# A change to a kernel

A Trainium2 kernel in raw Bass. Each change is traced through the code before it is run; then its result is given, and at the end why.

## The inputs

From the reference program:

~~~python
D_MODEL = 1024
BATCH = 1
SEQ = 128
DEPTH = 2
DEC_BATCH = 1
DEC_SEQ = 512
PAST_LEN = 128
GRID_W = 64
N_AB_LAYERS = (DEPTH + 1) // 2
N_CD_LAYERS = DEPTH // 2
MIX_WIDTH = D_MODEL
HEAD_DIM = 64
ROPE_THETA = 10000.0
RMS_EPS = 1e-6
Q_BLOCK = 128
CONV_W = 4
CONV_LEFT = 2
CONV_RIGHT = CONV_W - 1 - CONV_LEFT
LRU_WIDTH = MIX_WIDTH // 2
LRU_BLOCKS = 8
LRU_BW = LRU_WIDTH // LRU_BLOCKS
LRU_C = 8.0
DIFF_HEADS = (MIX_WIDTH // 2) // (2 * HEAD_DIM)
DIFF_QK = DIFF_HEADS * 2 * HEAD_DIM
DIFF_V = DIFF_HEADS * 2 * HEAD_DIM
IN_AB = 2 * LRU_WIDTH + 2 * DIFF_QK + DIFF_V
DELTA_HEADS = 4
DELTA_DK = (MIX_WIDTH // 2) // DELTA_HEADS
DELTA_DV = DELTA_DK
DELTA_WIDTH = DELTA_HEADS * DELTA_DV
DELTA_CONV_CH = 2 * DELTA_HEADS * DELTA_DK + DELTA_WIDTH
DELTA_CHUNK = 64
GQA_HEADS = (MIX_WIDTH // 2) // HEAD_DIM
GQA_KV_HEADS = 2
GQA_GROUP = GQA_HEADS // GQA_KV_HEADS
GQA_WIDTH = GQA_HEADS * HEAD_DIM
N_EXPERTS = 16
EC_CAPACITY_FACTOR = 2
EXPERT_FF = D_MODEL // 2
~~~

The reference program's inputs, by name, type and shape:

~~~text
x_prompt: float32 [1, 128, 1024]
x_sample: float32 [1, 512, 1024]
state_lru: float32 [1, 1, 2, 512]
cache_diff_k: float32 [1, 1, 128, 4, 2, 64]
cache_diff_v: float32 [1, 1, 128, 4, 128]
state_delta: float32 [1, 1, 2, 4, 128, 128]
cache_gqa_k: float32 [1, 1, 128, 2, 64]
cache_gqa_v: float32 [1, 1, 128, 2, 64]
c: float32 [1, 1024]
c_ctx: float32 [1024]
norm1_g: float32 [2, 1024]
norm2_g: float32 [2, 1024]
w_mod: float32 [2, 1024, 6144]
b_mod: float32 [2, 6144]
w_in_ab: float32 [1, 1024, 2560]
lru_conv_w: float32 [1, 4, 512]
lru_conv_b: float32 [1, 512]
lru_wa: float32 [1, 2, 8, 64, 64]
lru_ba: float32 [1, 2, 512]
lru_wi: float32 [1, 2, 8, 64, 64]
lru_bi: float32 [1, 2, 512]
lru_lam: float32 [1, 2, 512]
diff_q_gain: float32 [1, 64]
diff_k_gain: float32 [1, 64]
diff_lam: float32 [1, 4, 64]
diff_sub_gain: float32 [1, 128]
w_in_cd: float32 [1, 1024, 2832]
delta_conv_w: float32 [1, 4, 1536]
delta_a_log: float32 [1, 2, 4]
delta_dt_bias: float32 [1, 2, 4]
delta_norm_g: float32 [1, 128]
gqa_q_gain: float32 [1, 64]
gqa_k_gain: float32 [1, 64]
w_out: float32 [2, 1024, 1024]
router_w: float32 [2, 1024, 16]
exp_w1: float32 [2, 16, 1024, 512]
exp_w3: float32 [2, 16, 1024, 512]
exp_w2: float32 [2, 16, 512, 1024]
~~~

## The kernel

This version passes the check below. Parts that the changes do not touch are left out, as marked.

~~~python
from contextlib import ExitStack
import concourse.bass as bass
from concourse import mybir
F32 = mybir.dt.float32
U32 = mybir.dt.uint32
ACT = mybir.ActivationFunctionType
ALU = mybir.AluOpType
AX_X = mybir.AxisListType.X
P = 128
D = 1024
KD = D // P
NS, NP = 512, 128
T = NS + NP
NT = T // P
ST = NS // P
# ... lines 16 to 30 left out
class Units:
    def __init__(self, n=4):
        self.uses = [0] * n
        self.of = {}
        self.next = 0
    def add(self, name, pair=None):
# ... lines 37 to 39 left out
        self.uses[pair] += 1
        self.of[name] = (pair, self.uses[pair])
# ... lines 42 to 49 left out
def build(nc, io, outs):
    with ExitStack() as ctx:
        def sb(name, shape, dt=F32):
            return ctx.enter_context(nc.sbuf_tensor(name, shape, dt))
        sems = {}
        def S(name):
            if name not in sems:
                sems[name] = ctx.enter_context(nc.semaphore("s_" + name))
            return sems[name]
        PSUM = ctx.enter_context(nc.psum_tensor("pairs", [P, 4, 1024], F32))
        pair_full = [S(f"pair_full{i}") for i in range(4)]
        pair_free = [S(f"pair_free{i}") for i in range(4)]
        units = Units()
# ... lines 63 to 80 left out
        sm = sb("sm", [P, 640])
# ... lines 82 to 98 left out
        rows = ar(0, NT, D)
# ... lines 100 to 116 left out
        sps = sm[:, 200:208]
# ... lines 118 to 122 left out
        def take(pe, name, pair=None):
            pair, n = units.add(name, pair)
            if n > 1:
                pe.wait_ge(pair_free[pair], n - 1)
            return PSUM[:, pair, :]
        def finish(ins, name):
            ins.then_inc(pair_full[units.of[name][0]], 1)
        def filled(eng, name):
            pair, n = units.of[name]
            eng.wait_ge(pair_full[pair], n)
            return PSUM[:, pair, :]
        def release(ins, name):
            ins.then_inc(pair_free[units.of[name][0]], 1)
        def emptied(eng, name):
            pair, n = units.of[name]
            eng.wait_ge(pair_free[pair], n)
# ... lines 139 to 141 left out
        bank_of = lambda b: PSUM[:, b // 2, 512 * (b % 2):512 * (b % 2) + 512]
        def b_take(pe, name, b):
# ... lines 144 to 146 left out
            return bank_of(b)
        def b_finish(ins, name):
            ins.then_inc(bank_full[banks.of[name][0]], 1)
        def b_filled(eng, name):
            b, n = banks.of[name]
            eng.wait_ge(bank_full[b], n)
            return bank_of(b)
# ... lines 154 to 209 left out
        def setup_dma(act):
# ... lines 211 to 215 left out
            for t in range(ST):
                act.dma_start(rows[:, t, :], io["x_sample"][0, t * P:t * P + P, :]).then_inc(q, 16)
            act.dma_start(rows[:, ST, :], io["x_prompt"][0]).then_inc(q, 16)
# ... lines 219 to 236 left out
        def setup_gates_dma(act):
            q = S("late_here")
            for r in range(2):
                for i, w in enumerate(("lru_wa", "lru_wi")):
                    for half in range(2):
                        src = io[w][0, r].rearrange("(t h) c d -> h c t d", h=2)[half]
                        act.dma_start(wg[64 * half:64 * half + 64, 2 * r + i, :, 64 * half:64 * half + 64],
                                      src).then_inc(q, 16)
        LATE_ALL = 16 * (19 + 8)
        def setup_pe(pe):
            pe.wait_ge(S("cols_here"), 16 * 3)
            ps = take(pe, "cols")
            pe.transpose(ps[:, 0:P], ar(6000, 128), ident)
            finish(pe.transpose(ps[:, 512:628], ar(6200, 128)[0:116, :], ident[0:116, 0:116]), "cols")
# ... lines 251 to 253 left out
        def keep_busy(pe, ps, n):
            for _ in range(n):
                pe.matmul(ps[:, 0:512], ident, cst[:, 0:4, :].rearrange("p a b -> p (a b)"), start=True, stop=True)
        def flip_in_pe(pe, tag):
            for k in range(KD):
                ps = take(pe, (tag, k))
                for t in range(NT):
                    last = pe.transpose(ps[:, t * P:t * P + P], rows[:, t, k * P:k * P + P], ident)
                finish(last, (tag, k))
# ... lines 263 to 269 left out
        def softplus_act(act, step, x, e):
            step(act.activation(e, x, ACT.Abs))
            return act.activation(e, e, ACT.Exp, scale=-1.0)
# ... lines 273 to 294 left out
        def setup_late_act(act, step):
# ... lines 296 to 298 left out
            act.activation(sps[:, 2:4], sps[:, 0:2], ACT.Exp).then_inc(S("lam_exp"), 1)
# ... lines 300 to 307 left out
        def setup_late_dve(v, step):
# ... lines 309 to 319 left out
            v.tensor_reduce(sps[:, 0:2], ar(6400, 2, 64), AX_X, ALU.add).then_inc(S("lam_dot"), 1)
            v.wait_ge(S("lam_exp"), 1)
            step(v.tensor_tensor(sps[:, 4:5], sps[:, 3:4], sps[:, 2:3], ALU.subtract))
            step(v.tensor_scalar(nlam, sps[:, 4:5], -LAM_INIT, None, ALU.add))
# ... lines 324 to 334 left out
        def mod_rows_pe(pe, i, pair=None):
# ... lines 336 to 340 left out
            ps = take(pe, u, pair)
# ... lines 342 to 346 left out
            finish(last, u)
            chunk_last[c] = u
        def mod_turn_pe(pe, i, pair=None):
            emptied(pe, ("mod_rows", i))
            u = ("mod", i)
            ps = take(pe, u, pair)
            for f in range(4):
                last = pe.transpose(ps[:, f * P:f * P + P], mrow[i % 2][:, f * P:f * P + P], ident)
            finish(last, u)
# ... lines 356 to 360 left out
        def late_mod_rows(pe, i, j):
# ... lines 362 to 365 left out
            w, ps = chunk(all_mods[i]), bank_of(7)
# ... lines 367 to 430 left out
        def norm_pe(pe, l, n):
            u = ("nrm", l, n)
            ps = take(pe, u)
            if n:
                keep_busy(pe, ps, 2)
            pe.wait_ge(S("sq_add"), ADDS[l, n] + KD - 1)
            pe.matmul(ps[:, 0:NS], ones, ssum[:, 0:NS], start=True, stop=True)
            finish(pe.matmul(ps[:, NS:T], ones, ssum[:, NS:T], start=True, stop=True), u)
# ... lines 439 to 479 left out
        def proj_T_pe(pe, l, c):
            w = arrived(pe, ("in", l, c, 0))
            for f in range(4):
                u = ("pT", l, c, f)
                ps = take(pe, u)
                lhs = lambda k: w[:, k, f * P:f * P + P]
                if l == 0 and c == 0 and f == 0:
# ... lines 487 to 490 left out
                    finish(last, u)
                    continue
                mmk(pe, ps[:, 0:NS], lhs, lambda k: hT[:, k, 0:NS])
                finish(mmk(pe, ps[:, NS:T], lhs, lambda k: hT[:, k, NS:T]), u)
            chunk_last["in", l, c, 0] = u
        def proj_R_pe(pe, l, c):
            w = arrived(pe, ("in", l, c, 0))
            n = chunk_src(("in", l, c, 0))[1]
            for tp in range(3):
                u = ("pR", l, c, tp)
                ps = take(pe, u)
                if l == 1 and c == 4 and tp == 0:
                    keep_busy(pe, ps, 6)
# ... lines 504 to 508 left out
                    finish(last, u)
# ... lines 510 to 513 left out
                finish(last, u)
# ... lines 515 to 548 left out
        def conv_dve(v, step, out, src, w, b):
# ... lines 550 to 553 left out
            for tap in range(1, 4):
                ins = v.scalar_tensor_tensor(out=out, in0=src[:, tap:tap + UW], scalar=w(tap), in1=out,
# ... lines 556 to 559 left out
        def lru_pe(pe):
            pe.wait_ge(S("late_here"), LATE_ALL)
            for ct in range(4):
                pe.wait_ge(S("u_ready"), ct + 1)
                for q in range(4):
                    u = ("gate", ct, q)
                    ps = take(pe, u)
                    pe.matmul(ps[:, 0:NS], wg[:, q, ct, :], uT[:, ct, 0:NS], start=True, stop=True)
                    finish(pe.matmul(ps[:, NS:UW], wg[:, q, ct, :], uT[:, ct, NS:UW], start=True, stop=True), u)
# ... lines 569 to 574 left out
        def lru_act(act, step):
            act.wait_ge(S("qk_rows"), 1)
            for i in range(9):
                if i < 8:
# ... lines 579 to 590 left out
                    step(act.activation(a, tr, ACT.Exp, scale=hs[:, c8:c8 + 1], bias=hs[:, c8:c8 + 1]))
# ... lines 592 to 610 left out
        def lru_dve(v, step):
            filled(v, ("pR", 0, 4, 2))
            v.wait_ge(S("u_ready"), 4)
            for i in range(9):
# ... lines 615 to 622 left out
                if i >= 1:
# ... lines 624 to 630 left out
                    r = slice(None, None, 1 if d == 0 else -1)
# ... lines 632 to 638 left out
                    if d == 1:
# ... lines 640 to 643 left out
                        ins = v.tensor_tensor(hT[:, ct, :], hT[:, ct, :], ga[:, ct, :], ALU.mult)
# ... lines 645 to 669 left out
        aT = [ar(8192 + 640 * i, T) for i in range(2)]
        osb = qkv[:, :, 0:512]
        ITS = [(t, h) for t in range(NT) for h in range(4)]
# ... lines 673 to 698 left out
        def o_apply(v, step, x, rs, gain, gate_rows=None):
            x4 = x.rearrange("p (h d) -> p h d", d=P)
            step(v.tensor_tensor(x4, x4, rs.unsqueeze(2).broadcast_to((P, 4, P)), ALU.mult))
            ins = v.tensor_tensor(x4, x4, gain.unsqueeze(1).broadcast_to((P, 4, P)), ALU.mult)
            if gate_rows is not None:
                step(ins)
                ins = v.tensor_tensor(x, x, gate_rows, ALU.mult)
# ... lines 706 to 713 left out
        def diff_act(act, step):
# ... lines 715 to 717 left out
            def exps(i, c):
                n = T if ITS[i][0] < ST else P
                act.wait_ge(S("d_max"), 2 * i + c + 1)
                if i >= 2:
                    filled(act, ("daT", i - 2))
                u = ("ds", i, c)
                release(act.activation(pb[i % 2][:, c, 0:n], filled(act, u)[:, 0:n], ACT.Exp,
# ... lines 725 to 729 left out
            def turned(i):
                n = T if ITS[i][0] < ST else P
                u = ("daT", i)
                if i >= 2:
                    filled(act, ("do", i - 2))
                release(copy(act, aT[i % 2][:, 0:n], filled(act, u)[:, 0:n]), u)
            for i in range(len(ITS) + 4):
                if i < len(ITS):
                    exps(i, 0)
                if 0 <= i - 2 < len(ITS):
                    turned(i - 2)
                if i < len(ITS):
# ... lines 742 to 752 left out
            emptied(act, ("do", len(ITS) - 1))
# ... lines 754 to 767 left out
                mark(v).then_inc(S("qk_rows"), 1)
        def diff_dve(v, step):
            v.wait_ge(S("y_first"), 4)
            for tp in range(3):
                emptied(v, ("pR", 0, 4, tp))
            for h in range(4):
                release(v.tensor_copy(qT[:, h, :], filled(v, ("qT", h))[:, 0:T]), ("qT", h))
            def maxes(i, c):
                n = T if ITS[i][0] < ST else P
                if i >= 4:
                    emptied(v, ("ds", i - 4, 1))
                v.tensor_reduce(nmax(i, c), filled(v, ("ds", i, c))[:, 0:n], AX_X, ALU.max, negate=True)\
                    .then_inc(S("d_max"), 1)
            def combine(i):
                n = T if ITS[i][0] < ST else P
                emptied(v, ("ds", i, 0))
                emptied(v, ("ds", i, 1))
                step(v.reciprocal(rsum(i, 0, 2), psum_of(i, 0, 2)))
                step(v.scalar_tensor_tensor(out=ratio(i), in0=rsum(i, 1), scalar=nlam, in1=psum_of(i),
                                            op0=ALU.mult, op1=ALU.mult))
                v.scalar_tensor_tensor(out=pb[i % 2][:, 0, 0:n], in0=pb[i % 2][:, 1, 0:n], scalar=ratio(i),
                                       in1=pb[i % 2][:, 0, 0:n], op0=ALU.mult, op1=ALU.add).then_inc(S("d_comb"), 1)
            def rows_out(i):
                t, h = ITS[i]
                release(v.tensor_scalar(osb[:, t, h * P:h * P + P], filled(v, ("do", i))[:, 0:P], rsum(i), None,
                                        ALU.mult), ("do", i))
            for i in range(len(ITS) + 4):
                if 0 <= i - 4 < len(ITS):
                    rows_out(i - 4)
                if i < len(ITS):
                    maxes(i, 0)
                if i - 2 in MOD_AT:
                    late_mod_dve(v, step, MOD_AT[i - 2])
                if 0 <= i - 1 < len(ITS):
                    combine(i - 1)
                if i < len(ITS):
                    maxes(i, 1)
                if i >= 9 and i % 4 == 1:
                    t = i // 4 - 2
                    o_sum(v, t + 1, oscr, t)
            v.wait_ge(S("o_root"), 1)
            step(v.reciprocal(ssq[:, 0:16], ssq[:, 0:16]))
            o_apply(v, step, osb[:, 0, :], ssq[:, 0:4], dsg)
            o_apply(v, step, osb[:, 1, :], ssq[:, 4:8], dsg)
            o_sum(v, NT, oscr, ST)
            for t in (2, 3):
                o_apply(v, step, osb[:, t, :], ssq[:, 4 * t:4 * t + 4], dsg)
            v.wait_ge(S("o_root"), 2)
            step(v.reciprocal(ssq[:, 16:20], ssq[:, 16:20]))
            o_apply(v, step, osb[:, ST, :], ssq[:, 16:20], dsg)
        def diff_pe(pe):
            for tp in range(3):
                emptied(pe, ("pR", 0, 4, tp))
            pe.wait_ge(S("qk_rows"), 1)
            pe.wait_ge(S("late_here"), LATE_ALL)
            for h in range(4):
                u = ("kT", h)
                ps = take(pe, u)
                c = slice(h * P, h * P + P)
                pe.transpose(ps[:, 0:P], dk_c[:, c], ident)
                for t in range(NT):
                    last = pe.transpose(ps[:, (t + 1) * P:(t + 2) * P], kr[:, t, c], ident)
                finish(last, u)
                u = ("qT", h)
                ps = take(pe, u)
                for t in range(NT):
                    last = pe.transpose(ps[:, t * P:t * P + P], qr[:, t, c], ident)
                finish(last, u)
            emptied(pe, ("kT", 2))
            keep_busy(pe, PSUM[:, units.of["kT", 2][0], :], 3)
            for h in range(4):
                emptied(pe, ("kT", h))
                emptied(pe, ("qT", h))
            def scores(i, c):
                t, h = ITS[i]
                u = ("ds", i, c)
                ps = take(pe, u, c)
                q, k = qT[64 * c:64 * c + 64, h, t * P:t * P + P], kT[64 * c:64 * c + 64, h, :]
                if t < ST:
                    pe.matmul(ps[:, 0:512], q, k[:, 0:512], start=True, stop=True)
# ... lines 848 to 864 stand in the diff
                ps = take(pe, u, t % 4)
                for h in range(4):
                    last = pe.transpose(ps[:, h * P:h * P + P], osb[:, t, h * P:h * P + P], ident)
                finish(last, u)
            def turn(i):
                pe.wait_ge(S("d_comb"), i + 1)
                u = ("daT", i)
                ps = take(pe, u, 2)
                for j in range(NT if ITS[i][0] < ST else 1):
# ... lines 874 to 894 stand in the diff
            g.wait_ge(S("cache_k_ready"), 1)
            g.dma_start(outs["new_cache_diff_k"].rearrange("a b t h c d -> t (a b h c d)"), kr[:, ST, :])\
                .then_inc(S("caches"), 16)
            for tp in range(3):
                emptied(g, ("pR", 0, 4, tp))
            g.dma_start(outs["new_cache_diff_v"].rearrange("a b t h d -> t (a b h d)"), vr[:, ST, :])\
                .then_inc(S("caches"), 16)
            g.wait_ge(S("y_first"), 4)
            with nc.allow_non_contiguous_dma(reason="a small state"):
                g.dma_start(outs["new_state_lru"][0, 0].rearrange("r (c p) -> p (r c)", p=P), stl)\
                    .then_inc(S("caches"), 16)
        def out_pe(pe, l):
            if l == 0:
                pe.wait_ge(S("y_first"), 4)
                for t in range(NT):
                    emptied(pe, ("dyT", t))
            else:
                layer1_ready(pe)
            for c in range(2):
                w = arrived(pe, ("out", l, c, 0))
                for f in range(4):
                    u = ("out", l, 4 * c + f)
                    ps = take(pe, u)
                    lhs = lambda k: w[:, k, f * P:f * P + P]
                    mmk(pe, ps[:, 0:NS], lhs, lambda k: hT[:, k, 0:NS])
                    finish(mmk(pe, ps[:, NS:T], lhs, lambda k: hT[:, k, NS:T]), u)
                chunk_last["out", l, c, 0] = u
        def add_gated(v, l, m, k, ps, u):
            a, b = seg[0]
            v.scalar_tensor_tensor(out=xT[:, k, a:b], in0=ps[:, a:b], scalar=modt[:, l, 8 * m + k, 0:1],
                                   in1=xT[:, k, a:b], op0=ALU.mult, op1=ALU.add).then_inc(S("x_half"), 1)
            a, b = seg[1]
            release(v.scalar_tensor_tensor(out=xT[:, k, a:b], in0=ps[:, a:b], scalar=modt[:, l, 8 * m + k, 1:2],
                                           in1=xT[:, k, a:b], op0=ALU.mult, op1=ALU.add), u)
        def residual_dve(v, step, l, kind):
            nl, nn = (l, 1) if kind == "out" else (l + 1, 0)
            for k in range(KD):
                u = (kind, l, k)
                add_gated(v, l, 2 if kind == "out" else 5, k, filled(v, u), u)
                if k >= 2 and kind == "out":
                    norm_add(v, nl, nn, k - 1)
            if kind == "out":
                norm_add(v, nl, nn, KD - 1)
            v.wait_ge(S("x_half"), 8 * (2 * l + (1 if kind == "out" else 2)))
        lg = ar(18700, NT, NE)
        affT = ar(18800, T)[0:NE, :]
        g16 = ar(19500, CAP)[0:NE, :]
        i16 = ar(19600, CAP)[0:NE, :].bitcast(U32)
        i16f = ar(19700, CAP)[0:NE, :]
        gateT = ar(19968, NE)[0:CAP, :]
        idxT = ar(19984, NE)[0:CAP, :].bitcast(U32)
        hrow = ar(12800, NT, D)
        rows_m = ar(12800, NT, D)
        xrow = ar(12800, NT, D)
        grow = ar(17920, 2, D)
        def route_pe(pe, l):
            u = ("logit", l)
            ps = take(pe, u)
            keep_busy(pe, ps, 6)
            for k in range(KD):
                pe.wait_ge(S("h_ready"), 16 * (2 * l + 1) + 2 * k + 2)
                pe.matmul(ps[0:NE, 0:NS], wr[:, l, k, :], hT[:, k, 0:NS], start=(k == 0), stop=(k == KD - 1))
                last = pe.matmul(ps[0:NE, NS:T], wr[:, l, k, :], hT[:, k, NS:T], start=(k == 0), stop=(k == KD - 1))
            finish(last, u)
            for t in range(NT):
                u = ("hr", l, t)
                ps = take(pe, u)
                for k in range(KD):
                    last = pe.transpose(ps[:, k * P:k * P + P], hT[:, k, t * P:t * P + P], ident)
                finish(last, u)
                if t == 0:
                    emptied(pe, ("logit", l))
                    u = ("lrow", l)
                    ps = take(pe, u)
                    for j in range(NT):
                        last = pe.transpose(ps[:, NE * j:NE * j + NE], affT[:, j * P:j * P + P], ident[0:NE, 0:NE])
                    finish(last, u)
            pe.wait_ge(S("aff"), l + 1)
            u = ("affT", l)
            ps = take(pe, u)
            for t in range(NT):
                last = pe.transpose(ps[0:NE, t * P:t * P + P], lg[:, t, :], ident)
            finish(last, u)
            def residual_rows(tiles):
                for t in tiles:
                    u = ("xr", t)
                    ps = take(pe, u)
                    for k in range(KD):
                        last = pe.transpose(ps[:, k * P:k * P + P], xT[:, k, t * P:t * P + P], ident)
                    finish(last, u)
            if l == 1:
                pe.wait_ge(S("x_half"), 24)
                for k in range(4, KD):
                    emptied(pe, ("out", 1, k))
                residual_rows((0, 1, 2))
            pe.wait_ge(S("top"), l + 1)
            u = ("gi", l)
            ps = take(pe, u)
            pe.transpose(ps[0:CAP, 0:16], g16, ident[0:NE, 0:NE])
            finish(pe.transpose(ps[0:CAP, 16:32], i16f, ident[0:NE, 0:NE]), u)
            if l == 1:
                residual_rows((3, 4))
        def beside_first_pe(pe, l):
            if l == 0:
                return
            for g in range(2):
                u = ("grow", g)
                ps = take(pe, u, 1 + g)
                for k in range(KD):
                    col = modt[:, 1, 40 + k, g:g + 1].broadcast_to((P, P))
                    last = pe.matmul(ps[:, k * P:k * P + P], col, ident, start=True, stop=True)
                finish(last, u)
        def beside_first_act(act, l):
            if l == 0:
                return
            for g in range(2):
# ... lines 1011 to 1016 stand in the diff
                if t == 0:
                    act.wait_ge(S("lg_sub"), l + 1)
                    act.activation(lg, lg, ACT.Exp).then_inc(S("lg_exp"), 1)
            if l == 1:
                act.wait_ge(S("h_stored"), 32)
                for t in range(NT):
                    u = ("xr", t)
                    release(copy(act, xrow[:, t, :], filled(act, u)), u)
        def route_dve(v, step, l):
            u = ("logit", l)
            release(v.tensor_copy(affT, filled(v, u)[0:NE, 0:T]), u)
            u = ("lrow", l)
            ps = filled(v, u)[:, 0:80].rearrange("p (t e) -> p t e", e=NE)
            step(v.tensor_reduce(smx[:, 0:5], ps, AX_X, ALU.max))
            release(v.tensor_tensor(lg, ps, smx[:, 0:5].unsqueeze(2).broadcast_to((P, NT, NE)), ALU.subtract), u)
            emptied(v, u)
            mark(v).then_inc(S("lg_sub"), 1)
            v.wait_ge(S("lg_exp"), l + 1)
            step(v.tensor_reduce(smx[:, 5:10], lg, AX_X, ALU.add))
            step(v.reciprocal(smx[:, 5:10], smx[:, 5:10]))
            v.tensor_tensor(lg, lg, smx[:, 5:10].unsqueeze(2).broadcast_to((P, NT, NE)), ALU.mult)\
                .then_inc(S("aff"), 1)
            u = ("affT", l)
            release(v.tensor_copy(affT, filled(v, u)[0:NE, 0:T]), u)
            emptied(v, u)
            for (a, b), c0, rounds in ((seg[0], 0, CAPS // 8), (seg[1], CAPS, CAPP // 8)):
                for r in range(rounds):
                    c = slice(c0 + 8 * r, c0 + 8 * r + 8)
                    step(v.max(g16[:, c], affT[:, a:b]))
                    step(v.max_index(i16[:, c], g16[:, c], affT[:, a:b]))
                    step(v.match_replace(affT[:, a:b], g16[:, c], affT[:, a:b], -1.0))
            step(v.tensor_copy(i16f, i16))
            v.tensor_scalar(i16f[:, CAPS:CAP], i16f[:, CAPS:CAP], float(NS), None, ALU.add).then_inc(S("top"), 1)
            u = ("gi", l)
            ps = filled(v, u)
            step(v.tensor_copy(gateT, ps[0:CAP, 0:16]))
            release(v.tensor_copy(idxT, ps[0:CAP, 16:32]), u)
        def route_pool(g, l):
            for t in range(NT):
                emptied(g, ("hr", l, t))
            g.dma_start(DR["h", l].rearrange("(t p) d -> p t d", p=P), hrow).then_inc(S("h_stored"), 16)
        xe = [hflat[0:CAP, 1024 * i:1024 * i + 1024] for i in range(2)]
        ye = [hflat[0:CAP, 2048 + 1024 * i:3072 + 1024 * i] for i in range(2)]
        xeT = [ar(20000 + 640 * i, 2, 4 * CAP) for i in range(2)]
        hid = [ar(21280 + 320 * i, FT, CAP) for i in range(2)]
        slu = [hflat[:, 4096 + 320 * i:4416 + 320 * i].rearrange("p (f t) -> p f t", f=FT) for i in range(2)]
        PER = (1, 1, 2, 1)
        lin = [PSUM[:, 1, 0:FT * CAP].rearrange("p (f t) -> p f t", f=FT),
               PSUM[:, 2, :].rearrange("p (h b) -> p h b", h=2)[:, :, 0:2 * CAP].rearrange("p h (f t) -> p h f t", f=2)]
        lin_of = lambda j, f: lin[1][:, f // 2, f % 2, :] if j else lin[0][:, f, :]
        def moe_pe(pe, l):
            while units.next % 4:
                u = ("skip", l, units.next)
                take(pe, u)
                units.uses[units.of[u][0]] -= 1
            base = list(units.uses)
            moe_base[l] = base
            def take_at(pair, i, n):
                pe.wait_ge(pair_free[pair], i * PER[pair] + (base[pair] + n))
            def gather_T(i, par):
                pe.wait_ge(S(f"gathered{par}"), (i - par) * 8 + (16 + 128 * l))
                take_at(0, i, 0)
                ps = PSUM[:, 0, :]
                for k in range(KD):
                    o = 512 * (k // 4) + CAP * (k % 4)
                    last = pe.transpose(ps[:, o:o + CAP], xe[par][:, k::KD], ident[0:CAP, 0:CAP])
                last.then_inc(pair_full[0], 1)
            def expert(i, par, nxt):
                s = 3 - 3 * par
                w1, w3 = (slots[s + j].rearrange("p (k n) -> p k n", n=FF) for j in range(2))
                w2 = slots[s + 2].rearrange("p (k n) -> p k n", n=D)
                pe.wait_ge(pair_free[0], i + (base[0] + 1))
                for j, w in enumerate((w1, w3)):
                    pe.wait_ge(w_here[s + j], (i - par) * 8 + 16 * (slot_of["exp", l, s + j] + 1))
                    take_at(1 + j, i, 0)
                    for f in range(FT):
                        for k in range(KD):
                            rhs = xeT[par][:, k // 4, CAP * (k % 4):CAP * (k % 4) + CAP]
                            for c in range(0, P, 64):
                                last = pe.matmul(lin_of(j, f)[c:c + 64, :], w[:, k, f * P + c:f * P + c + 64], rhs,
# ... lines 1097 to 1103 left out
                for f0, f1 in ((0, 2), (2, FT)):
                    pe.wait_ge(pair_free[2], i * 2 + (base[2] + f1 // 2))
                    for half in range(2):
                        for f in range(f0, f1):
                            last = pe.matmul(PSUM[0:CAP, 3, 512 * half:512 * half + 512], hid[par][:, f, :],
                                             w2[:, f, 512 * half:512 * half + 512], start=(f == 0), stop=(f == FT - 1))
                last.then_inc(pair_full[3], 1)
            take_at(0, 0, 0)
            keep_busy(pe, PSUM[:, 0, :], 3)
            gather_T(0, 0)
            beside_first_pe(pe, l)
            base[1:] = units.uses[1:]
# ... lines 1116 to 1120 left out
            for pair in range(4):
                units.uses[pair] = base[pair] + NE * PER[pair]
        def moe_act_run(act, l):
            base = moe_base[l]
            def xt(i, par):
                act.wait_ge(pair_full[0], i + (base[0] + 1))
                ps = PSUM[:, 0, :].rearrange("p (a b) -> p a b", a=2)[:, :, 0:4 * CAP]
                act.activation(xeT[par], ps, ACT.Copy).then_inc(pair_free[0], 1)
            def expert(i, par, nxt):
                act.wait_ge(pair_full[1], i + (base[1] + 1))
                act.activation(slu[par], lin[0], ACT.Silu).then_inc(pair_free[1], 1)
# ... lines 1132 to 1135 left out
                act.activation(ye[par][:, 0:512], PSUM[0:CAP, 3, 0:512], ACT.Copy, scale=gateT[:, bass.ds(i, 1)])\
# ... lines 1137 to 1145 left out
        def moe_dve(v, l):
            base = moe_base[l]
            def expert(i, par):
                v.wait_ge(pair_free[1], i + (base[1] + 1))
                for h in range(2):
                    f = slice(2 * h, 2 * h + 2)
                    v.wait_ge(pair_full[2], i * 2 + (base[2] + h + 1))
                    v.tensor_tensor(hid[par][:, f, :], slu[par][:, f, :], lin[1][:, h], ALU.mult)\
                        .then_inc(pair_free[2], 1)
                v.wait_ge(pair_full[3], i + (base[3] + 1))
                v.wait_ge(S("y_low"), i + (16 * l + 1))
                v.tensor_scalar(ye[par][:, 512:1024], PSUM[0:CAP, 3, 512:1024], gateT[:, bass.ds(i, 1)], None,
                                ALU.mult).then_inc(pair_free[3], 1)
# ... lines 1159 to 1162 left out
        def moe_pool(g, l):
# ... lines 1164 to 1173 left out
            for e in range(NE):
                if e + 3 < NE:
                    gather(e + 3)
                g.wait_ge(pair_free[3], base[3] + e + 1)
# ... lines 1178 to 1231 left out
        def gather_sum_act(act, l):
            for par in range(2):
                act.wait_ge(S(f"y_room{par}"), 16 + 128 + 128 * l)
            for pair in range(4):
                act.wait_ge(pair_free[pair], moe_base[l][pair] + NE * PER[pair])
# ... lines 1237 to 1243 left out
        def sum_pe(pe, l):
            un = ("nrm", 1, 0)
            acc = take(pe, un, 3)
            keep_busy(pe, acc, 12)
            for k in range(KD + 3):
                if k < KD:
# ... lines 1250 to 1252 left out
                    ps = take(pe, u, k % 3)
                    for t in range(NT):
                        last = pe.transpose(ps[:, t * P:t * P + P], rows_m[:, t, k * P:k * P + P], ident)
                    finish(last, u)
# ... lines 1257 to 1261 left out
            finish(last, un)
# ... lines 1263 to 1293 left out
        gupper = PSUM[:, 3, :]
# ... lines 1295 to 1297 left out
        GP = [(t, m) for t in range(NT) for m in range(4)]
# ... lines 1299 to 1332 left out
        def gqa_rows_act(act, step, j):
            if j == 0:
                act.wait_ge(S("dl_lanes"), 9)
                act.activation(beta, beta, ACT.Tanh, scale=0.5).then_inc(S("dl_tanh"), 1)
                act.activation(anl.rearrange("p (e q) -> p e q", q=4), alog_e, ACT.Exp).then_inc(S("dl_tanh"), 1)
# ... lines 1338 to 1344 left out
        def gqa_act(act, step):
            for g in range(4):
                release(copy(act, gqT[:, g, :], filled(act, ("gqT", g))[:, 0:T]), ("gqT", g))
            def exps(j, e):
# ... lines 1349 to 1357 left out
                release(act.activation(gp[j % 2][:, e, 0:n], filled(act, u)[:, 0:n], ACT.Exp, bias=nmax(j, e),
# ... lines 1359 to 1371 left out
        def decay_dve(v, step):
# ... lines 1373 to 1376 left out
            for x in range(2):
                for c, r in enumerate((slice(0, CK), slice(CK, P))):
# ... lines 1379 to 1386 left out
            for c, r in enumerate((slice(0, CK), slice(CK, P))):
# ... lines 1388 to 1460 left out
        def gqa_pe(pe):
            pe.wait_ge(S("qk_rows"), 2)
            pe.wait_ge(S("gqa_cache"), 32)
            for g in range(4):
                u = ("gqT", g)
                ps = take(pe, u)
                for t in range(NT):
                    last = pe.transpose(ps[:, t * P:t * P + P], z2[:, t, 16 + g * P:16 + g * P + P], ident)
                finish(last, u)
            for n in range(2):
                u = ("gkT", n)
                ps = take(pe, u)
# ... lines 1473 to 1475 left out
                finish(last, u)
            emptied(pe, ("gqT", 2))
            keep_busy(pe, PSUM[:, units.of["gqT", 2][0], :], 3)
# ... lines 1479 to 1482 left out
            def scores(j, e):
                t, m = GP[j]
                u = ("gs", j, e)
                ps = take(pe, u, e)
                r = slice(64 * e, 64 * e + 64)
                q, k = gqT[r, m, t * P:t * P + P], gkT[r, m // 2, :]
                if t < ST:
                    pe.matmul(ps[:, 0:512], q, k[:, 0:512], start=True, stop=True)
                    finish(pe.matmul(ps[:, 512:T], q, k[:, 512:T], start=True, stop=True), u)
                else:
                    finish(pe.matmul(ps[:, 0:P], q, k[:, T:768], start=True, stop=True), u)
            def turn(j, e):
                nk = NT if GP[j][0] < ST else 1
                pe.wait_ge(S("g_norm"), 2 * j + e + 1)
                u = ("gaT", j)
                ps = take(pe, u, 2) if e == 0 else PSUM[:, 2, :]
                for b in range(nk):
                    k = e * nk + b
# ... lines 1501 to 1504 left out
                    if k == (5 if nk == NT else 1):
                        finish(ins, u)
                    elif k == 9:
                        ins.then_inc(S("g_rest"), 1)
            def rows(j):
                t, m = GP[j]
                nk = NT if t < ST else 1
                if j:
                    pe.wait_ge(S("g_result_read"), j)
                emptied(pe, ("gaT", j))
                if nk == NT:
                    pe.wait_ge(S("g_rest_read"), j + 1)
                o = 64 * (m // 2)
                for b in range(nk):
                    vals = z2[:, ST, 656 + o:720 + o] if t == ST else \
                        gv_c[:, o:o + HD] if b == 0 else z2[:, b - 1, 656 + o:720 + o]
                    for e in range(2):
                        last = pe.matmul(gupper[64 * e:64 * e + 64, 512:640], vals,
                                         gaT[j % 2][:, (e * nk + b) * P:(e * nk + b + 1) * P], start=(b == 0),
                                         stop=(b == nk - 1))
                last.then_inc(S("g_result"), 1)
            pe.wait_ge(pair_free[3], units.uses[3])
            for i in range(len(GP) + 2):
# ... lines 1528 to 1530 left out
                if 0 <= i - 2 < len(GP):
                    rows(i - 2)
# ... lines 1533 to 1543 left out
        HALF = [slice(0, CK), slice(CK, P)]
# ... lines 1545 to 1585 left out
        two_of = lambda e: PSUM[:, e, :].rearrange("p (k x) -> p k x", k=2)[:, :, 0:256]
        two_of64 = lambda e: two_of(e).rearrange("p k (h c) -> p k h c", c=CK)
        def conv_pe(pe):
            for ct in range(12):
                pe.wait_ge(S("cv_silu"), ct + 1)
                u = ("cvT", ct)
                ps = take(pe, u)
# ... lines 1593 to 1601 left out
                finish(last, u)
# ... lines 1603 to 1628 left out
        def decay_pe(pe):
            pe.wait_ge(S("dl_g"), 1)
            ps = take(pe, "G")
# ... lines 1632 to 1637 left out
            finish(last, "G")
            for j in range(2):
                pe.wait_ge(S("dl_diag"), j + 1)
                u = ("dec", j)
                finish(dec_sums(pe, take(pe, u, 2 + j), j), u)
        def delta_pe(pe):
            conv_pe(pe)
            for p in range(4):
                pe.wait_ge(pair_free[p], units.uses[p])
# ... lines 1647 to 1675 left out
            def am(j):
# ... lines 1677 to 1680 left out
                ps, pt = bank_of(2 * (j % 2)), b_take(pe, ut, 2 * (j % 2) + 1)
# ... lines 1682 to 1698 left out
            def level_x(j, s):
                b_emptied(pe, ("w", j, s))
                ut = ("xT", j, s)
                ps, pt = bank_of(2 * (j % 2)), b_take(pe, ut, 2 * (j % 2) + 1)
# ... lines 1703 to 1726 left out
            def spare():
                if banks.uses[7]:
                    pe.wait_ge(bank_free[7], banks.uses[7])
                keep_busy(pe, bank_of(7), 1)
# ... lines 1731 to 1749 left out
            def state_b(j):
# ... lines 1751 to 1756 left out
                ps = bank_of(7)
# ... lines 1758 to 1772 left out
            keep_busy(pe, bank_of(7), 6)
            for m in TILE_ORDER[:2]:
                kq(m)
                keep_busy(pe, bank_of(7), 1)
                kk(m)
            keep_busy(pe, bank_of(7), 2)
# ... lines 1779 to 1818 left out
            pe.wait_ge(bank_free[6], banks.uses[6])
            keep_busy(pe, bank_of(6), 6)
            pe.wait_ge(S("o_done"), 10)
            for b in range(8):
                pe.wait_ge(bank_free[b], banks.uses[b])
            for b in range(4):
                u = ("cyT", b)
                ps = take(pe, u)
# ... lines 1827 to 1832 left out
                finish(last, u)
        qsq, ksq = ar(18040, NT * 4, P), ar(2560, NT * 4, P)
        heads5 = lambda x: x.rearrange("p (t h) d -> p t h d", h=4)
        def decay_exp(act, j):
            (emptied if j < 2 else b_emptied)(act, ("dec", j))
            act.activation(decays(j), decays(j), ACT.Exp).then_inc(S("dl_exp"), 1)
        def decay_act(act):
            act.wait_ge(S("dl_gsm"), 1)
            act.activation(eG, gsm[:, 0:40], ACT.Exp).then_inc(S("dl_eg"), 1)
            act.activation(eGL, eGL, ACT.Exp).then_inc(S("dl_eg"), 1)
            act.activation(gsm[:, 80:160], gsm[:, 80:160], ACT.Exp).then_inc(S("dl_eg"), 1)
# ... lines 1844 to 2345 left out
~~~

## The check

Each version is built for the chip and then run in the instruction-level simulator with its race detector on. The run must end, and the outputs must be finite and agree with the reference within bounds. A version can fail by a data race, a semaphore race, a deadlock, NaN or inf, wrong values, a read of memory that it has not written, or a refusal by the build. The simulator fills memory that was never written with NaN and refuses most reads of bytes that still belong to an earlier tile.

## Change 1, to the kernel above

~~~diff
--- before.py
+++ after.py
@@ -848,17 +848,25 @@
                     finish(pe.matmul(ps[:, 512:T], q, k[:, 512:T], start=True, stop=True), u)
                 else:
                     finish(pe.matmul(ps[:, 0:P], q, k[:, T:768], start=True, stop=True), u)
-            def rows(i):
+            def rows(i, half):
                 t, h = ITS[i]
                 nk = NT if t < ST else 1
                 u = ("do", i)
-                ps = take(pe, u, 3)
-                emptied(pe, ("daT", i))
+                r = slice(64 - 64 * half, 128 - 64 * half)
+                if half == 0:
+                    take(pe, u, 3)
+                    emptied(pe, ("daT", i))
+                else:
+                    pe.wait_ge(S("d_half"), i + 1)
                 for j in range(nk):
                     vals = vr[:, ST, h * P:h * P + P] if t == ST else \
                         dv_c[:, h * P:h * P + P] if j == 0 else vr[:, j - 1, h * P:h * P + P]
-                    last = pe.matmul(ps[:, 0:P], aT[i % 2][:, j * P:j * P + P], vals, start=(j == 0), stop=(j == nk - 1))
-                finish(last, u)
+                    last = pe.matmul(PSUM[:, 3, 0:P], aT[i % 2][r, j * P:j * P + P], vals[r], start=(half == j == 0),
+                                     stop=(half == 1 and j == nk - 1))
+                if half == 1:
+                    finish(last, u)
+                else:
+                    last.then_inc(S("d_half"), 1)
             def dy_turn(t):
                 pe.wait_ge(S("o_done"), t + 1)
                 u = ("dyT", t)
@@ -874,21 +882,27 @@
                     last = pe.transpose(ps[:, j * P:j * P + P], pb[i % 2][:, 0, j * P:j * P + P], ident)
                 finish(last, u)
             pe.wait_ge(pair_free[3], units.uses[3])
+            pe.wait_ge(pair_free[2], units.uses[2])
             for i in range(len(ITS) + 3):
+                if 0 <= i - 3 < len(ITS):
+                    rows(i - 3, 0)
                 if i < len(ITS):
                     scores(i, 0)
                 if 0 <= i - 2 < len(ITS):
                     turn(i - 2)
+                if i < 2:
+                    keep_busy(pe, PSUM[:, 2, :], 3 if i == 0 else 2)
                 if i - 1 in MOD_AT:
                     late_mod_turn(pe, MOD_AT[i - 1], mrow[MOD_AT[i - 1] % 2])
                 if i < len(ITS):
                     scores(i, 1)
                 if 0 <= i - 3 < len(ITS):
-                    rows(i - 3)
+                    rows(i - 3, 1)
                 if i in MOD_AT:
                     late_mod_rows(pe, MOD_AT[i], 0)
                     late_mod_rows(pe, MOD_AT[i], 1)
             pe.wait_ge(bank_free[7], banks.uses[7])
+            keep_busy(pe, bank_of(7), 3)
             for t in range(NT):
                 dy_turn(t)
         def layer0_outputs(g):
@@ -1011,6 +1025,7 @@
                 u = ("grow", g)
                 release(copy(act, grow[:, g, :], filled(act, u)), u)
         def route_act(act, step, l):
+            act.activation(sps[:, 6:7], sps[:, 6:7], ACT.Exp)
             for t in range(NT):
                 u = ("hr", l, t)
                 release(copy(act, hrow[:, t, :], filled(act, u)), u)
~~~

### Trace

1. Hunks in order.
 - `rows(i, half)`: splits the value product into two K=64 halves. It touches `aT`, `vr`/`dv_c`, `PSUM[:, 3, 0:128]` (bank 6) and a new semaphore `d_half`.
 - Before the loop: a new wait on `pair_free[2]`.
 - Loop: `rows(i - 3, 0)` moves to the head of a trip and `rows(i - 3, 1)` keeps the old place. `keep_busy` on `PSUM[:, 2, :]` (bank 4) is added for i = 0 and 1.
 - After the loop: `keep_busy` on `bank_of(7)`, 3 times.
 - `route_act`: an in-place Exp on `sps[:, 6:7]`, column 206 of `sm`.

2. Slices and flags. `r = slice(64 - 64 * half, 128 - 64 * half)` gives partitions 64:128 for half 0 and 0:64 for half 1. Together they cover K = 128 once. `start=(half == j == 0)` chains to half == j and j == 0: true at (0,0), false at (1,0), and false at (1,1) because j is 1. `stop` is true only at half 1, j = nk-1. For t < 4 there are 5+5 matmuls with one start; for t == ST, nk = 1 and there are 1+1. Both operands start at the same partition, 64 or 0, the row tiles that `scores` already uses through `qT[64 * c:64 * c + 64, ...]`. The output is 128 partitions by 128 fp32, inside one bank. Legal.

3. Does anything clear the written-bits of bank 6 between the halves? Between them run `scores(i, 0)` (pair 0, banks 0-1), `turn(i-2)` (pair 2, banks 4-5), `late_mod_turn` and `scores(i, 1)` (pair 1). The first matmul of a group clears only its own 2 KiB bank, by the Trainium skill's PSUM page. `late_mod_rows` uses `bank_of(7)`, which is `PSUM[:, 3, 512:1024]`. The body of `late_mod_turn` is left out; no printed line puts it in bank 6, and the loop is followed by a wait on `bank_free[7]`. The bits set by half 0 stand for half 1 on the printed lines.

4. Two row tiles write bank 6. The PSUM page warns that TensorE writes from different row tiles into one bank × quadrant collide if they overlap. Half 0 ends with `last.then_inc(S("d_half"), 1)` and half 1 begins with `pe.wait_ge(S("d_half"), i + 1)`. Tile 0: value 1, wait 1. Tile 10: value 11, wait 11. Tile 19: value 20, wait 20. One increment per tile, all on PE in order, so no other increment can meet the wait. It sits on the last matmul, and matmuls complete in program order, so all of half 0 has landed. From half 1 of tile i to half 0 of tile i+1, `take(pe, u, 3)` waits for the release made by `rows_out(i)`, itself behind `filled`. That also keeps the Vector read apart from the next write.

5. The overlap that the split invites: half 0 (rows 64:128, bank 6) beside `scores(i, 0)` (rows 0:64, banks 0-1), and `scores(i, 1)` (rows 64:128, banks 2-3) beside half 1 (rows 0:64, bank 6). The banks are different in each case.

6. `units` bookkeeping. `take` runs only for half 0, so ("do", i) counts one use; `finish` runs only for half 1, so there is one `pair_full[3]` increment; `rows_out` makes one release. The counts for `filled(v, ("do", i))` are unchanged.

7. Reuse of `aT`. `turned(i)` for i >= 2 runs `filled(act, ("do", i - 2))` before it writes `aT[i % 2]`. That increment comes from half 1, later than half 0, so both readers are done. First read: half 0 runs `emptied(pe, ("daT", i))`, and half 1 follows it.

8. Does the earlier half 0 close a cycle? Trip i = 3: `take` for do 0 needs the earlier pair-3 uses, already awaited; `emptied` daT 0 needs Act's `turned(0)` in its trip 2, after `exps(2, 0)`, which needs scores(2, 0) and turn(0) from PE trip 2. Both are issued.
 Trip i = 10: do 7 needs `rows_out(6)`, the first operation of Vector trip 10. Vector trip 9 needs scores (9, 0) and (9, 1) from PE trip 9, and `combine(8)`, which needs Act `exps(8, 0)` and `exps(8, 1)`, which need turn(6) from PE trip 8. do 6 was finished by PE trip 9. `turned(7)` is in Act trip 9 after `exps(9, 0)`, which needs turn(7) of PE trip 9. Nothing asks for scores(10, 0).
 Last, i = 22: do 19 needs `rows_out(18)` in Vector trip 22, with do 18 finished in PE trip 21, and `turned(19)` in Act trip 21, with turn(19) issued in PE trip 21. No cycle.

9. The late mod part of that order. In Vector trip i-1, `late_mod_dve` handles key i-3, whose `late_mod_turn` stood in PE trip i-2. The Act tail is left out, but `turn(i-2)` already took pair 2 after the release by `turned(i-3)`, with only scores(i, 0) before it in the trip; the Act side gains no later dependency. The bodies of the late mod helpers and of `o_sum` are not printed.

10. `keep_busy` in pair 2. At i = 0 and 1, `turn` has not run (it starts at i = 2). The new `pe.wait_ge(pair_free[2], units.uses[2])` requires every earlier use of pair 2 to be released, and those include kT/qT units whose releases were awaited just above. Bank 4 has no reader then. At i = 2, transposes for daT 0 follow on the same PE queue, both full-row operations, and overwrite; bank 4 contents 0:512 are rewritten before Act reads, and for t = 0 five transposes fill 0:640. `ident` and `cst[:, 0:4, :]` feed the same helper earlier.

11. `keep_busy(pe, bank_of(7), 3)` follows `pe.wait_ge(bank_free[7], banks.uses[7])`, so bank 7's readers are done. The last `rows_out` may still read bank 6, another bank. `dy_turn(3)` takes pair 3 behind its own free wait and writes 0:512, bank 6. Closed.

12. `act.activation(sps[:, 6:7], sps[:, 6:7], ACT.Exp)`. Who writes column 6 first? The printed writers are 0:2 (`tensor_reduce`), 2:4 (Exp) and 4:5 (subtract); `nlam` has an unprinted place. Column 6, or a memset of `sm`, would stand in the left-out lines. If it were never written, the read would be of NaN-filled memory. The printed lines do not decide it. Its value is read by no printed consumer, so it appears to serve only to bring in the Exp table; two applications to a small finite value stay finite.

13. Could that write race? If column 6 were `nlam`, its last use is `combine(19)` on Vector, before `rows_out(19)`, and Act passes `emptied(act, ("do", len(ITS) - 1))` before leaving `diff_act`. That case is ordered. The l = 1 instance reads what l = 0 wrote on the same strict-FIFO queue, with many Act copies and waits between. A [P, 1] fp32 SBUF operand in place is legal.

14. Weighing. The riskiest printed access is half 1 writing bank 6 from another row tile while the group is open; `pe.wait_ge(S("d_half"), i + 1)` closes it, and no other group is seen to start in bank 6. The open point is the first writer of `sps[:, 6:7]`, which would show as a read of unwritten memory. No fault follows from the printed lines, so the forecast is a pass with that reservation.

Verdict before the run: it passes the check (chance of passing: 71 in 100).

### Result

The version read memory that it had not written, or went out of bounds.

~~~text
RuntimeError: Attempt to read data for sbuf tensor sm (id: 23) accessed memory that's uninitialized
~~~

## Trying a fix

Step 12 left open who first writes column 6 of `sps`; the message settles it: `sm` is the tensor, and `sps[:, 6:7]`, column 206, has no earlier writer. The Exp needs initialised, finite input, so `ident` supplies it; the unread result stays in column 6.

~~~diff
--- before.py
+++ after.py
@@ -1026,5 +1026,5 @@
                 release(copy(act, grow[:, g, :], filled(act, u)), u)
         def route_act(act, step, l):
-            act.activation(sps[:, 6:7], sps[:, 6:7], ACT.Exp)
+            act.activation(sps[:, 6:7], ident[:, 0:1], ACT.Exp)
             for t in range(NT):
                 u = ("hr", l, t)
~~~

Both calls of `route_act` now read a column of the identity, 0 or 1, so the result is finite. `ident` was written before the PE transposes that Act has already waited for through `filled`, and later transposes still need it unchanged. No semaphore count or space changes. What remains is a later fault hidden behind the stop, such as the second write of column 6 at l = 1, which follows the first on the same in-order queue. Chance of passing: 90 in 100.

The patched version passed the check.

The run confirms that the read of column 6 was the fault. The patch cures it: the Exp keeps its place, and no overlap, wait or part of the change is given up. "The message settles it" goes too far, since the message names no column. That `ident` holds 0 or 1 is inferred from its use; its setup is left out. The patched version was not run on a chip, and no hunk was tested alone.

## Why change 1 failed

The deciding rule is the check's own: an activation like this one may not read memory never written, and an operand used in place is read before that instruction writes it. On a chip the likely effect is nil (not run): the Trainium skill's ScalarE page sends NaN or infinity to a per-function constant, and no printed line uses the result. The instruction likely serves only to bring in the Exp table early.

The trace in hindsight. Step 12 asked the right question, "Who writes column 6 first?", but step 14 then forecast a pass "with that reservation". The assumption was that a writer stood in the left-out lines. The printed code leaned the other way: no printed line but the added one names the column, and a result with no printed consumer suggests fresh scratch that nothing had cause to fill.

Step 12's "stay finite" and step 13's case of `nlam` are conditional and hold, but neither shows that the column had been written. Step 14 also weighed half 1's write of bank 6 as the riskiest printed access, when the open read was the one that failed.

The flags in step 2 and the `d_half` counts in step 4 hold, and the patched version keeps those lines.

To carry over. When a change adds an instruction, a dummy activation included, find an earlier writer for everything that it reads; an output that is only written needs none. Used in place on a scratch column that nothing has written, the instruction reads unwritten memory.
